# A change to a kernel

A Trainium2 kernel in raw Bass for eight cores. Each change is traced through the code before it is run; then its result is given, and at the end why.

## The inputs

From the reference program:

~~~python
D_MODEL = 1024
BATCH = 8
SEQ = 2048
DEPTH = 1
DEC_BATCH = 128
DEC_SEQ = 1
PAST_LEN = 16384
PAGE_SIZE = 128
LRU_WIDTH = 768
N_LRU_BLOCKS = 6
LRU_BLOCK = LRU_WIDTH // N_LRU_BLOCKS
LRU_CONV = 4
LRU_C = 8.0
SC_WIDTH = 768
SC_GROUPS = 6
SC_CONV = 3
N_MEM = 256
XA_HEADS = 4
XA_HEAD_DIM = 128
XA_WIDTH = XA_HEADS * XA_HEAD_DIM
N_BRANCH = 3
EPS = 1e-6
IN_COLS = 2 * LRU_WIDTH + 4 * SC_WIDTH + 2 * XA_WIDTH + N_BRANCH * D_MODEL
SPLIT_POINTS = (
    LRU_WIDTH,
    2 * LRU_WIDTH,
    2 * LRU_WIDTH + SC_WIDTH,
    2 * LRU_WIDTH + 2 * SC_WIDTH,
    2 * LRU_WIDTH + 3 * SC_WIDTH,
    2 * LRU_WIDTH + 4 * SC_WIDTH,
    2 * LRU_WIDTH + 4 * SC_WIDTH + XA_WIDTH,
    2 * LRU_WIDTH + 4 * SC_WIDTH + 2 * XA_WIDTH,
)
kernel_name = "hawk_shortconv_memxattn_step"
def setup_inputs(seed: int = 0) -> dict:
    key = jax.random.key(seed)
    ks = jax.random.split(key, 32)
    f32 = jnp.float32
    nrm = lambda k, shape, s: (jax.random.normal(k, shape, f32) * s)
    x_prompt = nrm(ks[0], (BATCH, SEQ, D_MODEL), 1.0)
    x_sample = nrm(ks[1], (DEC_BATCH, DEC_SEQ, D_MODEL), 1.0)
    cache_mem_k = nrm(ks[2], (DEPTH, DEC_BATCH, N_MEM, XA_HEADS, XA_HEAD_DIM), 1.0)
    cache_mem_v = nrm(ks[3], (DEPTH, DEC_BATCH, N_MEM, XA_HEADS, XA_HEAD_DIM), 1.0)
    state_lru_h = nrm(ks[4], (DEPTH, DEC_BATCH, LRU_WIDTH), 0.5)
    state_lru_conv = nrm(ks[5], (DEPTH, DEC_BATCH, LRU_CONV - 1, LRU_WIDTH), 1.0)
    state_sconv = nrm(ks[6], (DEPTH, DEC_BATCH, SC_CONV - 1, SC_WIDTH), 1.0)
    mem_prompt = nrm(ks[7], (BATCH, N_MEM, D_MODEL), 1.0)
    norm_g = 1.0 + nrm(ks[8], (DEPTH, D_MODEL), 0.02)
    mem_norm_g = 1.0 + nrm(ks[9], (DEPTH, D_MODEL), 0.02)
    w_in = nrm(ks[10], (DEPTH, D_MODEL, IN_COLS), D_MODEL ** -0.5)
    lru_conv_w = nrm(ks[11], (DEPTH, LRU_CONV, LRU_WIDTH), LRU_CONV ** -0.5)
    lru_conv_b = nrm(ks[12], (DEPTH, LRU_WIDTH), 0.01)
    lru_wa = nrm(ks[13], (DEPTH, N_LRU_BLOCKS, LRU_BLOCK, LRU_BLOCK), LRU_BLOCK ** -0.5)
    lru_ba = nrm(ks[14], (DEPTH, LRU_WIDTH), 0.01)
    lru_wx = nrm(ks[15], (DEPTH, N_LRU_BLOCKS, LRU_BLOCK, LRU_BLOCK), LRU_BLOCK ** -0.5)
    lru_bx = nrm(ks[16], (DEPTH, LRU_WIDTH), 0.01)
    a_c = jax.random.uniform(ks[17], (DEPTH, LRU_WIDTH), f32, 0.9, 0.999)
    a0 = a_c ** (1.0 / LRU_C)
    lru_lambda = jnp.log(a0) - jnp.log1p(-a0)
    lru_wo = nrm(ks[18], (DEPTH, LRU_WIDTH, D_MODEL), LRU_WIDTH ** -0.5)
    sconv_w = nrm(ks[19], (DEPTH, SC_CONV, SC_WIDTH), SC_CONV ** -0.5)
    sconv_wo = nrm(ks[20], (DEPTH, SC_WIDTH, D_MODEL), SC_WIDTH ** -0.5)
    xa_wk = nrm(ks[21], (DEPTH, D_MODEL, XA_WIDTH), D_MODEL ** -0.5)
    xa_wv = nrm(ks[22], (DEPTH, D_MODEL, XA_WIDTH), D_MODEL ** -0.5)
    xa_wo = nrm(ks[23], (DEPTH, XA_WIDTH, D_MODEL), XA_WIDTH ** -0.5)
    w_out = nrm(ks[24], (DEPTH, D_MODEL, D_MODEL), D_MODEL ** -0.5)
    final_norm_g = 1.0 + nrm(ks[25], (D_MODEL,), 0.02)
    return {
        "x_prompt": x_prompt, "x_sample": x_sample,
        "cache_mem_k": cache_mem_k, "cache_mem_v": cache_mem_v,
        "state_lru_h": state_lru_h, "state_lru_conv": state_lru_conv,
        "state_sconv": state_sconv, "mem_prompt": mem_prompt,
        "norm_g": norm_g, "mem_norm_g": mem_norm_g, "w_in": w_in,
        "lru_conv_w": lru_conv_w, "lru_conv_b": lru_conv_b,
        "lru_wa": lru_wa, "lru_ba": lru_ba, "lru_wx": lru_wx, "lru_bx": lru_bx,
        "lru_lambda": lru_lambda, "lru_wo": lru_wo,
        "sconv_w": sconv_w, "sconv_wo": sconv_wo,
        "xa_wk": xa_wk, "xa_wv": xa_wv, "xa_wo": xa_wo,
        "w_out": w_out, "final_norm_g": final_norm_g,
    }
~~~

## The kernel

This version passes the check below. Parts that the changes do not touch are left out, as marked.

~~~python
import math
from contextlib import ExitStack
import numpy as np
import concourse.bass as bass
import concourse.mybir as mybir
from concourse.bass_utils import run_bass_kernel_spmd
F32 = mybir.dt.float32
BF16 = mybir.dt.bfloat16
AF = mybir.ActivationFunctionType
ALU = mybir.AluOpType
AX = mybir.AxisListType
NCORES = 8
T = 2048
TS = 16
TT = T + TS
D = 1024
KC = 8
W = 768
NCH = 6
NM = 256
XW = 512
# ... lines 22 to 26 left out
NU = 3
EV = 100
AB = 23.4
# ... lines 30 to 35 stand in the diff
C_LX, C_LG, C_SB, C_SCG, C_SH, C_SG, C_Q, C_QG, C_MG = 0, 768, 1536, 2304, 3072, 3840, 4608, 5120, 5632
class Tok:
    __slots__ = ("name", "w", "r", "alias", "rng", "group", "handle")
# ... lines 39 to 46 left out
class Stream:
    def __init__(self, key, sem):
        self.key = key
        self.sem = sem
# ... lines 51 to 53 left out
class Sched:
    def __init__(self, nc):
        self.nc = nc
        self.sems = {}
# ... lines 58 to 60 left out
    def add_stream(self, key, sem):
        self.sems[key] = sem
        self.streams[key] = Stream(key, sem)
    def add_dma_sem(self, key, sem):
        self.sems[key] = sem
        self.dma_cnt[key] = 0
    def _needs(self, st, reads, writes, dma=False):
# ... lines 68 to 94 left out
    def op(self, key, fns, reads, writes):
        st = self.streams[key]
        waits = self._needs(st, reads, writes)
        st.cnt += 1
        sems, sem = self.sems, st.sem
        def run(eng):
            for k, v in waits:
                eng.wait_ge(sems[k], v)
            for f in fns:
                ins = f(eng)
# ... lines 105 to 111 stand in the diff
        sems = self.sems
        def run(eng):
# ... lines 114 to 120 stand in the diff
        self._done((semkey, self.dma_cnt[semkey]), reads, writes)
    def finish(self, block):
        for k, v in self.stored.items():
            if self.streams["sp"].seen.get(k, 0) < v:
                self.streams["sp"].ops.append(lambda e, k=k, v=v: e.wait_ge(self.sems[k], v))
        ss = self.streams
        def mk(key):
            def body(eng):
# ... lines 129 to 136 left out
class Ring:
    def __init__(self, name, aps, toks, sem=None):
# ... lines 139 to 141 left out
        self.sem = sem
# ... lines 143 to 163 left out
class Handle:
    __slots__ = ("ring", "phys", "left", "tok", "last", "size")
# ... lines 166 to 171 left out
        self.tok = Tok(ring.name, handle=self)
    @property
    def ap(self):
        if self.size == 2:
# ... lines 176 to 182 stand in the diff
LN = frozenset((6,))
class Graph:
    def __init__(self):
        self.tasks = []
# ... lines 187 to 192 stand in the diff
        out = set()
        if mine[0] is None:
            return out
        for o, tasks in self.touch.items():
# ... lines 197 to 200 left out
            if any(a and b and a[0] < b[1] and b[0] < a[1] for a in mine for b in theirs):
                out.update(tasks)
        return out
    def _add(self, eng, dur, fns, reads, writes, prio, tset=None, dma=None):
# ... lines 205 to 210 stand in the diff
                t.hs.append(k.handle)
                k.handle.left += 1
        preds = set()
        for k in t.reads:
            if k in self.lw:
                preds.add(self.lw[k])
        for k in t.writes:
# ... lines 218 to 230 left out
        t.preds = preds
        t.npred = len(preds)
        t.succ = []
        t.pf = 0.0
        t.start = None
        t.xgate = []
# ... lines 237 to 240 left out
    def pe(self, fns, n, reads, writes, prio, hold=()):
        t = self._add("pe", n, fns, reads, writes, prio)
        for h in hold:
            t.hs.append(h)
            h.left += 1
        return t
    def act(self, fn, n, reads, writes, prio, tset=None, ptr=0, psum=False):
        return self._add("act", (n + (200 if psum else 245) + 110 * ptr) / 1200.0, [fn], reads, writes, prio, tset)
    def dve(self, fn, n, reads, writes, prio, mode=1.0):
        return self._add("dve", (n / mode + 180) / 960.0, [fn], reads, writes, prio)
    def after(self, t, p):
        if p is not t and p not in t.preds:
            t.preds.add(p)
            t.npred += 1
# ... lines 255 to 263 stand in the diff
        for t in self.tasks:
            for h in t.hs:
                users.setdefault(h, []).append(t)
# ... lines 267 to 273 left out
        for t in self.tasks:
# ... lines 275 to 278 left out
            for h in t.hs:
                if h.ring.name != "psum" or users[h][0] is not t:
                    continue
                for c in users[h]:
                    if c.eng != "pe":
                        t.etset = t.etset or c.tset
                        t.gate += [p for p in c.preds if p not in users[h] and not after(p, t, set())]
    def run(self, S, verbose=False):
# ... lines 287 to 293 stand in the diff
            if t.npred == 0:
                ready[t.eng].append(t)
        left = len(self.tasks)
        log = []
        while left:
# ... lines 299 to 347 left out
            dur = t.dur
            if t.tset is not None:
# ... lines 350 to 352 left out
                else:
                    curset = t.tset
                    dur += 1.29
            end = start + dur
            t.start = start
            free[t.eng] = end
# ... lines 359 to 368 stand in the diff
                if h.left == 0:
                    for i in range(h.phys, h.phys + h.size):
                        h.ring.busy[i] = False
                        h.ring.avail[i] = h.last
            for s in t.succ:
                s.npred -= 1
                if s.pf < fin:
                    s.pf = fin
                if s.npred == 0:
                    ready[s.eng].append(s)
            left -= 1
            log.append((start, end, t))
            mp = lambda k: [k] if k.handle is None else k.handle.ring.toks[k.handle.phys:k.handle.phys + k.handle.size]
            reads, writes = [m for k in t.reads for m in mp(k)], [m for k in t.writes for m in mp(k)]
            if t.dma is not None:
                pairs, _, sem = t.dma
# ... lines 385 to 391 stand in the diff
        for t in self.tasks:
            t.preds = t.preds
        self.span = max(e for _, e, _ in log)
# ... lines 395 to 397 left out
def build_program(verbose=False):
    nc = bass.Bass("TRN2", target_bir_lowering=False)
    def din(name, shape):
        return nc.dram_tensor(name, shape, F32, kind="ExternalInput").ap()
# ... lines 402 to 411 left out
    st_lc = din("st_lc", [TS, 3 * W])
    st_sc = din("st_sc", [TS, 2 * W])
    w_in = din("w_in", [IN_COLS // 128, 128, D])
    lru_wab = din("lru_wab", [128, 2 * NCH * 128])
    lru_wo = din("lru_wo", [8, 128, W])
    sconv_wo = din("sconv_wo", [8, 128, W])
    xa_wk = din("xa_wk", [128, KC * XW])
    xa_wv = din("xa_wv", [128, KC * XW])
# ... lines 420 to 425 stand in the diff
    o_pv = dout("o_pv", [NM, XW])
    o_T = dout("o_T", [128, NCH * 54])
    o_lc = dout("o_lc", [TS, 2 * W])
    o_sc = dout("o_sc", [TS, W])
    es = ExitStack()
    with es:
        def sb(name, shape, dt):
            return es.enter_context(nc.sbuf_tensor(name, shape, dt))
# ... lines 434 to 437 left out
        class Mem:
            def __init__(self, name, off, n, dt):
                self.name, self.off, self.n, self.dt = name, off, n, dt
                nb = n * (4 if dt == F32 else 2)
                assert off % 4 == 0 and nb % 4 == 0 and off + nb <= RB, (name, off, nb)
                self.rng = (off, off + nb)
                a = R[:, off // 4:(off + nb) // 4]
                self.ap = a if dt == F32 else a.bitcast(BF16)
                state["g"] += 1
                self.group = state["g"]
                self.t = self.tok()
            def tok(self, name=None):
                t = Tok(name or self.name, self.rng, self.group)
                for o in ranged:
                    if o.group != t.group and o.rng[0] < t.rng[1] and t.rng[0] < o.rng[1]:
                        o.alias.append(t)
                        t.alias.append(o)
                ranged.append(t)
                return t
# ... lines 457 to 466 left out
        gA = m_gA.ap.rearrange("p (k t) -> p k t", k=NCH)
# ... lines 468 to 475 left out
        m_SIT = alloc("SIT", 36 * TS, F32)
# ... lines 477 to 483 left out
        ident, identb, onesb, pT, dv, stat = m_ident.ap, m_identb.ap, m_ones.ap, m_pT.ap, m_dv.ap, m_stat.ap
        SIT = m_SIT.ap.rearrange("p (a b) -> p a b", a=36)
        SO = m_SO.ap.rearrange("p (a b) -> p a b", a=NCH)
# ... lines 487 to 495 left out
        m_xc = front("xc", TT, F32)
# ... lines 497 to 507 left out
        m_a2 = side("a2", 0, TT, F32)
# ... lines 509 to 516 left out
        S = Sched(nc)
        G = Graph()
        for k in ["pe", "act", "dve", "pool", "sp"]:
            S.add_stream(k, es.enter_context(nc.semaphore("s_" + k)))
        def dsem(k):
            S.add_dma_sem(k, es.enter_context(nc.semaphore("d_" + k)))
            return k
        def ring(name, mems, dma=False):
            if dma:
                for i in range(len(mems)):
                    dsem(f"{name}{i}")
# ... lines 528 to 546 left out
        dsem("par")
        G.dma("sp", [(pT, par[:, :])], 42000, [], [m_pT.t], -99.5, "par")
        def wload(ap, prio):
            k = ap.shape[1] // 128
            hw = Handle(w2ring if 2 <= state["nw"] < 6 else wring)
            G.dma("pool", [(lambda: hw.ap[:, 0:k * 128], ap)], k * 65536, [], [hw.tok], prio, None)
            state["nw"] += 1
            if "pre" in state:
                G.after(G.tasks[-1], state["pre"])
            return hw, (lambda i: hw.ap[:, i * 128:(i + 1) * 128])
        def w_in_cols(c0):
            return w_in[c0 // 128]
        def unit(lhs, nk, rhs, u, reads, prio, hold=()):
            ps = Handle(PS)
            def mm(k, b):
# ... lines 562 to 568 stand in the diff
        def cols(arr2d, u, off=0):
            return arr2d[:, off + u * UW: off + (u + 1) * UW].rearrange("p (b c) -> p b c", b=2)
        def usl(u):
            return utoks(u * UW, (u + 1) * UW)
        class Piece:
# ... lines 574 to 579 left out
            def dst(self, arr2d, off=0):
# ... lines 581 to 583 left out
        def proj(c0, prio, lead=30.0, hold=((), (), ())):
            hw, lhs = pre.pop(c0) if c0 in pre else wload(w_in_cols(c0), prio - lead)
            return [unit(lhs, KC, uT, u, [hw.tok] + usl(u), prio + 2.4 * u, hold[u]) for u in range(NU)]
        def pieces(c0, prio, split):
            if not split:
                return [Piece(u * UW, UW, ps) for u, ps in enumerate(proj(c0, prio))]
            hw, lhs = pre.pop(c0) if c0 in pre else wload(w_in_cols(c0), prio - 30)
            out = []
            for i, (g0, g1) in enumerate(GROUPS):
                ps = Handle(PS, 1)
                cuts = list(range(g0, g1, 128)) + [g1] if i < BYTILE else [g0, g1]
                for a, b in zip(cuts, cuts[1:]):
                    def mm(k, a=a, b=b, g0=g0, ps=ps):
                        return lambda e: e.matmul(ps.ap[:, a - g0:b - g0], lhs(k), uT[:, k, a:b], start=(k == 0), stop=(k == KC - 1))
# ... lines 598 to 611 left out
        m_mnT = side("mnT", 20640, KC * NM, BF16)
        mnT = m_mnT.ap.rearrange("p (k t) -> p k t", k=KC)
        m_junk = Mem("junk", m_xcb.off, 1026, BF16)
        t_uT = [m_uT.tok(f"uT{i}") for i in range(17)]
        t_mn = [m_mnT.tok(f"mn{i}") for i in range(2)]
        def utoks(c0, c1):
# ... lines 618 to 634 stand in the diff
                G.dve(scale, 1024, [x_.tok, t_st[ti]], [xn_.tok], prio, mode=1.5)
            else:
                G.pool(scale, 1.1, [x_.tok, t_st[ti]], [xn_.tok], prio)
            def tr(kc):
                return lambda e: e.transpose(ps.ap.bitcast(BF16)[:, kc * 128:kc * 128 + nr],
                                             xn_.ap[0:nr, kc * 128:(kc + 1) * 128], identb[0:nr, 0:nr])
            t_tr.append(G.pe([tr(kc) for kc in range(KC)], 0.65, [xn_.tok, m_identb.t], [ps.tok], prio))
            G.dve(lambda e: e.tensor_tensor(
                out=dst, in0=ps.ap.bitcast(BF16)[:, 0:1024].rearrange("p (k t) -> p k t", k=KC)[:, :, 0:nr],
                in1=gcols.unsqueeze(2).to_broadcast([128, KC, nr]), op=ALU.mult), KC * nr,
                [ps.tok, m_pT.t], [tdst], prio)
            return x_.tok
        first = [C_Q, C_Q + 128, C_Q + 256, C_Q + 384, C_LG, C_SG, C_LX, C_SB, C_LG + 128, C_SCG, C_SH, C_SG + 128, C_LX + 128]
# ... lines 648 to 653 stand in the diff
                    G.after(G.tasks[-1], t_rs[i - 1])
                w_toks.append(hw.tok)
                last = G.tasks[-1]
# ... lines 657 to 665 stand in the diff
        G.after(t, t_xd[15])
        t_dram = [Tok(f"dram{i}") for i in range(8)]
        t = G.dma("sp", [(o_lc[:, :], st_lc[:, W:3 * W]), (o_sc[:, :], st_sc[:, W:2 * W])], 150000, [], [t_dram[0]], 30, "out", True)
# ... lines 669 to 671 left out
        SITn = SIT.rearrange("p (n s) b -> p n s b", s=6)
        m_tmp = Mem("pretmp", PERM + 1792, NCH * TS, F32)
        tmp = m_tmp.ap.rearrange("p (n b) -> p n b", n=NCH)
        for (dst, mdst, first, taps) in ((preA, m_preA, bc(40), [(0, 16), (1, 22), (2, 28)]), (preB, m_preB, None, [(4, 64), (5, 70)])):
# ... lines 676 to 692 left out
        lxp, xc, xcb, thr, thi, a2 = m_lxp.ap, m_xc.ap, m_xcb.ap, m_thr.ap, m_thi.ap, m_a2.ap
        scg, cy, cinp = m_scg.ap, m_scg.ap, m_cinp.ap
        t_gA = [[m_gA.tok(f"gA{n}_{u}") for u in range(NU)] for n in range(NCH)]
        t_gB = [[m_gB.tok(f"gB{n}_{u}") for u in range(NU)] for n in range(NCH)]
        t_lx = [m_lxp.tok(f"lx{u}") for u in range(NU)]
        t_lx0 = m_lxp.tok("lxpad")
        t_ci = [m_cinp.tok(f"ci{u}") for u in range(NU)]
        t_ci0 = m_cinp.tok("cipad")
        t_sc = [m_scg.tok(f"scg{u}") for u in range(NU)]
        t_thr = [m_thr.tok(f"thr{u}") for u in range(NU)]
        t_thi = [m_thi.tok(f"thi{u}") for u in range(NU)]
        t_xcP, t_xcS = m_xc.tok("xcP"), m_xc.tok("xcS")
        t_SO = m_SO.tok("SO")
        dsem("wab")
        t = G.dma("pool", [(m_wab.ap, lru_wab[:, :])],
              800000, [], [m_wab.t], 5, "wab")
        G.after(t, t_rs[16])
        def branch_A_lg(n, P):
            for p in pieces(C_LG + n * 128, P, n == 0):
                G.act(lambda e, p=p: e.activation(out=p.dst(gA[:, n]), in_=p.src(), func=AF.Silu), p.n,
                      [p.tok], [t_gA[n][u] for u in p.us], P - EV + p.u, SILU, psum=True)
        def branch_A_lx(n, P):
# ... lines 715 to 720 stand in the diff
            for k in range(1, 4):
                G.dve(lambda e, k=k: e.scalar_tensor_tensor(out=xc[:, 0:T], in0=lxp[:, k:k + T], scalar=cw(k), in1=xc[:, 0:T],
# ... lines 723 to 730 stand in the diff
            for gi, (dst, tdst, bcol) in enumerate(((thr, t_thr, 12 + n), (thi, t_thi, 18 + n))):
                for u in range(NU):
                    ps = unit(lambda k, gi=gi: wab[:, gi, n, :], 1, xcb3, u, [m_wab.t, m_xcb.t], P + u + 3 * gi)
                    G.act(lambda e, ps=ps, dst=dst, u=u, bcol=bcol: e.activation(
# ... lines 735 to 740 stand in the diff
                  t_thr + [m_dv.t], t_thr, P, EXP, ptr=2)
            G.dve(lambda e: e.scalar_tensor_tensor(out=thi, in0=thi, scalar=1.0, in1=xc, op0=ALU.add, op1=ALU.mult), TT,
                  t_thi + [t_xcP, t_xcS], t_thi, P)
            G.dve(lambda e: e.tensor_scalar(out=a2, in0=a2, scalar1=1.0 - 2.0 ** -24, scalar2=None, op0=ALU.min), TT, [m_a2.t], [m_a2.t],
                  P, mode=2)
            G.act(lambda e: e.activation(out=a2, in_=a2, func=AF.Ln, scale=-0.25, bias=cst[:, 1:2]), TT, [m_a2.t, m_cst.t], [m_a2.t],
# ... lines 747 to 762 stand in the diff
                      [p.tok], [t_gB[n][u] for u in p.us], P - EV + p.u, SILU, psum=True)
        def branch_B_sb(n, P):
            for u, ps in enumerate(proj(C_SB + n * 128, P)):
                G.dve(lambda e, ps=ps, u=u: e.tensor_tensor(out=cols(gB[:, n], u), in0=pv(ps), in1=cols(gB[:, n], u), op=ALU.mult), UW,
                      [ps.tok, t_gB[n][u]], [t_gB[n][u]], P - EV + u)
        def branch_B_c(n, P):
            G.dve(lambda e: e.memset(cinp[:, 0:2], 0.0), 2, [], [t_ci0], P - 20)
# ... lines 770 to 778 stand in the diff
            for k in (1, 2):
                G.dve(lambda e, k=k: e.scalar_tensor_tensor(out=cy[:, 0:T], in0=cinp[:, k:k + T], scalar=sw(k), in1=cy[:, 0:T],
                                                            op0=ALU.mult, op1=ALU.add), T, [t_ci0] + t_ci + t_sc, t_sc, P + 4)
            G.dve(lambda e: e.scalar_tensor_tensor(out=cy[:, T:TT], in0=cinp[:, 2 + T:2 + TT], scalar=sw(2), in1=preB[:, n, :],
# ... lines 783 to 790 stand in the diff
        m_kT = side("kT", 20576, 4 * NM, BF16)
        m_vb = side("vb", 22624, 2 * XW, BF16)
        kT = m_kT.ap.rearrange("p (k t) -> p k t", k=4)
        vb = m_vb.ap.rearrange("p (k t) -> p k t", k=2)
        for k in ("wk", "wv"):
            dsem(k)
        def kv(P):
            pss = []
            for (m, src, sem) in ((m_wk, xa_wk, "wk"), (m_wv, xa_wv, "wv")):
                v = m.ap.rearrange("p (k c) -> p k c", k=KC)
                G.dma("pool", [(m.ap, src[:, :])], 2097152, [], [m.t], P - 20, sem)
                ps = Handle(PS)
                for mc in range(2):
                    def mm(k, mc=mc, v=v, ps=ps):
                        return lambda e: e.matmul(ps.ap[:, mc * 512:(mc + 1) * 512], mnT[:, k, mc * 128:(mc + 1) * 128], v[:, k, :],
                                                  start=(k == 0), stop=(k == KC - 1))
# ... lines 807 to 821 left out
        qs = m_qs.ap
# ... lines 823 to 828 left out
        OGB = [0, 512, 1024, 1536, T, TT]
        def ogt(hd, c0, c1):
            return [t_og[hd][i] for i in range(5) if OGB[i] < c1 and c0 < OGB[i + 1]]
        def heads_q(hd, P):
            for p in pieces(C_Q + hd * 128, P, True):
                c = p.c0
                G.act(lambda e, p=p: e.copy(out=p.dst(og[:, hd]), in_=p.src()), p.n, [p.tok], ogt(hd, c, c + p.n), P - EV + p.u, psum=True)
# ... lines 836 to 841 stand in the diff
                      [t_og[i][4] for i in range(4)], [m_tq.t], P)
            ps = Handle(PS, 1)
            G.pe([lambda e: e.transpose(ps.ap.bitcast(BF16)[:, 0:128], m_tq.ap, identb)], 0.1, [m_tq.t, m_identb.t], [ps.tok], P)
            G.dve(lambda e: e.tensor_copy(qs, ps.ap.bitcast(BF16)[:, 0:128]), 128, [ps.tok], [m_qs.t], P)
        def attend(hd, P):
            sg_ = Handle(sgring)
            for u, ps in enumerate(proj(C_QG + hd * 128, P)):
                G.act(lambda e, ps=ps, u=u: e.activation(out=cols(sg_.ap, u), in_=pv(ps), func=AF.Silu), UW,
                      [ps.tok], [sg_.tok], P - EV + u, SILU, psum=True)
            G.dve(lambda e: e.tensor_copy(sgs[:, hd, :], sg_.ap[:, T:TT]), 16, [sg_.tok], [m_sgs.t], P)
            P += 6.79
# ... lines 853 to 858 stand in the diff
                    return lambda e: e.matmul(ps.ap[:, mc * 512:(mc + 1) * 512], kT[:, hd, mc * 128:(mc + 1) * 128],
                                              og[:, hd, c0:c0 + 512], start=True, stop=True)
                G.pe([s1(mc) for mc in range(2)], 0.45, [m_kT.t, t_q], [ps.tok], P1, [pe_])
# ... lines 862 to 873 left out
                G.dve(lambda e, ps2=ps2, rd_=rd_: e.tensor_tensor(out=rd_.ap, in0=ps2.ap[:, 0:512], in1=rd_.ap, op=ALU.mult), 512,
                      [ps2.tok, rd_.tok], [rd_.tok], P1 - 20)
                G.dve(lambda e, rd_=rd_, c0=c0: e.tensor_tensor(out=og[:, hd, c0:c0 + 512], in0=rd_.ap, in1=sg_.ap[:, c0:c0 + 512],
                                                                op=ALU.mult), 512, [rd_.tok, sg_.tok], [t_q], P1)
        pos = 0.0
# ... lines 879 to 884 stand in the diff
            step(heads_q, hd)
# ... lines 886 to 897 stand in the diff
                step(attend, n - 1, d=14.6)
            if n + 1 < NCH:
                step(branch_A_lg, n + 1)
# ... lines 901 to 923 left out
        def sample_scores(P, dP):
            kring, prring = ring("Kb", m_Kb, True), ring("prod", [m_prod])
            Sall, sm = m_Sall.ap, m_sm.ap
            for s in range(TS):
# ... lines 928 to 933 left out
                G.dve(lambda e, s=s, pr_=pr_: e.tensor_reduce(out=Sall[:, s * 8:(s + 1) * 8], in_=pr_.ap.rearrange("p (m d) -> p m d", m=8),
                                                              axis=AX.X, op=ALU.add), 1024, [pr_.tok], [m_Sall.t], P1)
            P2 = P + TS * dP
            dsem("sall")
# ... lines 938 to 956 left out
        def sample_values(P, dP):
# ... lines 958 to 960 left out
            for r in range(4):
# ... lines 962 to 968 left out
                def mm(c, g, r=r, vs=vs, ps=ps):
                    return lambda e: e.matmul(ps.ap[32 * g:32 * g + 32, 0:512], Pm[:, c, r * 4 + g, :],
                                              vs[g].ap[:, c * 512:(c + 1) * 512], start=(c == 0), stop=(c == 1))
# ... lines 972 to 989 left out
        dsem("wo")
# ... lines 991 to 994 left out
        def fix_samples(P):
            ps = Handle(PS, 1)
            for j in range(NJS):
                hw, lhs = wload(xwo[j], P - 30)
                G.pe([lambda e, j=j, k=k, lhs=lhs: e.matmul(ps.ap[:, j * TS:(j + 1) * TS], lhs(k), og[:, k, T:TT], start=(k == 0), stop=(k == 3))
                      for k in range(4)], 0.25, [hw.tok] + [t_og[hd][4] for hd in range(4)], [ps.tok], P)
            G.dve(lambda e: e.scalar_tensor_tensor(out=thS, in0=thS, scalar=1.0, in1=ps.ap[:, 0:NJS * TS].rearrange("p (j b) -> p j b", j=NJS),
                                                   op0=ALU.add, op1=ALU.mult), NJS * TS, [ps.tok, m_thS.t], [m_thS.t], P)
            tm = [t_mT[j][2] for j in range(NJS)]
            G.dve(lambda e: e.tensor_tensor(out=mT[:, 0:NJS, T:TT], in0=acS, in1=thS, op=ALU.add), NJS * TS, [m_thS.t, m_acS.t] + tm, tm, P)
        b3 = lambda a: a.rearrange("p (b c) -> p b c", b=2)
# ... lines 1006 to 1018 stand in the diff
                for u in range(NU):
                    th_ = ths[u]
# ... lines 1021 to 1028 left out
                    dst = acc if xi == 0 else th_
                    G.dve(lambda e, zp=zp, th_=th_, dst=dst: e.scalar_tensor_tensor(
                        out=b3(dst.ap), in0=b3(th_.ap), scalar=1.0, in1=pv(zp), op0=ALU.add, op1=ALU.mult), UW,
                        [th_.tok, zp.tok], [dst.tok], Px - 20)
                    if xi == 1:
                        G.pool(lambda e, acc=acc, th_=th_: e.tensor_tensor(out=acc.ap, in0=acc.ap, in1=th_.ap, op=ALU.add), 1.6,
                               [acc.tok, th_.tok], [acc.tok], Px)
                        if u == 2 and j < NJS:
                            G.pool(lambda e, acc=acc, j=j: e.tensor_copy(acS[:, j, :], acc.ap[:, UW - TS:UW]), 0.2, [acc.tok], [m_acS.t], Px)
                    elif xi == 2:
                        G.pool(lambda e, acc=acc, th_=th_, u=u, j=j: e.tensor_tensor(
# ... lines 1040 to 1045 stand in the diff
        PF = PM + 8 * 36
        m_xa = [Mem(f"xa{i}", m_og.off + i * 4096, 1024, F32) for i in range(4)]
        m_xc = [Mem(f"xg{i}", m_gB.off + i * 4096, 1024, F32) for i in range(6)]
        m_yr = [Mem(f"yr{i}", m_uT.off + i * 4096, 1024, F32) for i in range(6)]
        m_fgb = Mem("fgb", m_uT.off + 6 * 4096, 1024, F32)
        m_jk = Mem("jk", m_uT.off + 7 * 4096, 512, F32)
        m_fgs = Mem("fgs", m_uT.off + 7 * 4096 + 2048, 256, F32)
# ... lines 1053 to 1058 left out
        for k in ("fgb", "fgs", "xs4", "ys4"):
            dsem(k)
# ... lines 1061 to 1066 left out
        def power(col, prio, src=None, other=None):
# ... lines 1068 to 1075 left out
        def tile_mm(ti, b, ap):
            c0 = ti * 128
            return [lambda e, k=k: e.matmul(ap(), mT[:, k, c0:c0 + 128], wo[:, k, b * 512:(b + 1) * 512],
                                            start=(k == 0), stop=(k == KC - 1)) for k in range(KC)]
        def tile_reads(c0, c1):
            return [t_mT[j][u] for j in range(8) for u in range(NU) if u * UW < c1 and c0 < (u + 1) * UW] + t_wo
        def whole_tile(ti, P, last):
# ... lines 1083 to 1089 stand in the diff
            if last is not None and ti < 13:
                G.after(last, res)
            G.act(lambda e: e.activation(out=m_jk2.ap, in_=y_.ap, func=AF.Square, scale=RS, accum_out=stat[:, col:col + 1]), 1024 + 225,
                  [y_.tok], [m_jk2.t, t_st[col]], P)
            power(col, P - 10)
            parts = 2 if ti == 14 else 1
            for b in range(parts):
                h = slice(b * 1024 // parts, (b + 1) * 1024 // parts)
                fin = G.dve(lambda e, h=h: e.scalar_tensor_tensor(
# ... lines 1099 to 1102 left out
        def sample_tile(P, last):
# ... lines 1104 to 1124 left out
            fin = G.dve(lambda e: e.scalar_tensor_tensor(out=ys4, in0=ys4, scalar=stat[:, col:col + 1], in1=m_fgs.ap, op0=ALU.mult,
# ... lines 1126 to 1128 left out
        def last_tile(ti, P, last):
            x_, yl, yg = Handle(xaring if ti % 10 < 4 else xgring), m_yl.ap, m_yg.ap
# ... lines 1131 to 1147 left out
            G.dve(lambda e: e.tensor_scalar(out=yg[:, 512:1024], in0=yg[:, 512:1024], scalar1=rs, scalar2=None, op0=ALU.mult), 512,
                  [tg_[1], t_st[38]], [tg_[1]], P)
            for b in (1, 0):
                h = slice(b * 512, (b + 1) * 512)
                G.dma("sp", [(y_p[ti * 128:(ti + 1) * 128, h], yg[:, h])], 262144, [tg_[b]], [], P, "yl" + str(b), True)
        dsem("yl0")
        dsem("yl1")
# ... lines 1155 to 1160 stand in the diff
                last_tile(ti, P, last)
            else:
                last = whole_tile(ti, P, last)
        G.run(S, verbose)
        S.finish(block)
# ... lines 1166 to 1173 left out
def kernel(x_prompt, x_sample, cache_mem_k, cache_mem_v, state_lru_h, state_lru_conv, state_sconv, mem_prompt,
# ... lines 1175 to 1177 left out
    def rows(a, width):
        a = f(a)
        k, n = a.shape[0] // 128, a.shape[1] // width
        return f(a.reshape(k, 128, n, width).transpose(2, 1, 0, 3).reshape(n, 128, k * width))
    shared = {
        "par": f(np.concatenate([np.asarray(a).reshape(-1, 128) for a in (
            norm_g[0], mem_norm_g[0], lru_conv_w[0], lru_conv_b[0], lru_ba[0], lru_bx[0], lru_lambda[0], sconv_w[0])]).T),
# ... lines 1185 to 1191 stand in the diff
        sl = slice(c * TS, (c + 1) * TS)
        m = dict(shared)
        m["xp"] = f(x_prompt[c])
        m["xs"] = f(np.asarray(x_sample)[sl, 0, :])
        m["xs_q"] = f(np.concatenate([x_prompt[c, T - TS:], np.asarray(x_sample)[sl, 0, :]]).reshape(2 * TS, 4, 256).transpose(1, 0, 2)).reshape(128, 256)
        m["memp"] = f(mem_prompt[c])
        m["ck"] = f(np.asarray(cache_mem_k)[0, sl].reshape(TS, 2, TS, 8, 4, 128).transpose(2, 1, 0, 4, 3, 5)).reshape(TS, 128, 1024)
# ... lines 1199 to 1204 left out
        in_maps.append(m)
    nc = _get_program()
    res = run_bass_kernel_spmd(nc, in_maps, core_ids=list(range(NCORES)))
    rs = res.results
    cat = lambda k: np.concatenate([np.asarray(r[k]) for r in rs], axis=0)
    y_prompt = np.stack([np.asarray(r["y_p"]) for r in rs], axis=0).astype(np.float32)
    y_sample = cat("y_s").reshape(NCORES, 4, 2, TS, 256)[:, :, 1].transpose(0, 2, 1, 3).reshape(NCORES * TS, 1, D).astype(np.float32)
# ... lines 1212 to 1219 stand in the diff
~~~

## The check

Each version is built for the chip and then run in the instruction-level simulator with its race detector on. The run must end, and the outputs must be finite and agree with the reference within bounds. A version can fail by a data race, a semaphore race, a deadlock, NaN or inf, wrong values, a read of memory that it has not written, or a refusal by the build. The simulator fills memory that was never written with NaN and refuses most reads of bytes that still belong to an earlier tile.

## Change 1, to the kernel above

~~~diff
--- before.py
+++ after.py
@@ -30,6 +30,7 @@
 KVP = 16.23
 LEAD = 3
 WARM = 96
+TURN = range(5, 16)
 RS = 1.0 / math.sqrt(1024)
 GROUPS = ((0, 384), (384, 768), (768, 1152), (1152, 1536), (1536, 1792), (1792, 2064))
 BYTILE = 3
@@ -105,7 +106,7 @@
             ins.then_inc(sem, 1)
         st.ops.append(run)
         self._done((key, st.cnt), reads, writes)
-    def dma(self, key, semkey, pairs, reads, writes, stores):
+    def dma(self, key, semkey, pairs, reads, writes, stores, turn=False):
         st = self.streams[key]
         waits = self._needs(st, reads, writes, True)
         self.dma_cnt[semkey] += 16 * len(pairs)
@@ -114,7 +115,10 @@
             for k, v in waits:
                 eng.wait_ge(sems[k], v)
             for out, in_ in pairs:
-                eng.dma_start(out=out, in_=in_).then_inc(sems[semkey], 16)
+                if turn:
+                    eng.dma_start(out=out, in_=in_, transpose=True).then_inc(sems[semkey], 16)
+                else:
+                    eng.dma_start(out=out, in_=in_).then_inc(sems[semkey], 16)
         st.ops.append(run)
         if stores:
             self.stored[semkey] = self.dma_cnt[semkey]
@@ -176,7 +180,8 @@
             return self.ring.wide[self.phys // 2]
         return self.ring.aps[self.phys]
 class Task:
-    __slots__ = ("i", "eng", "dur", "fns", "reads", "writes", "prio", "hs", "tset", "npred", "succ", "pf", "dma", "preds", "start", "gate", "etset", "xgate", "stores")
+    __slots__ = ("i", "eng", "dur", "fns", "reads", "writes", "prio", "hs", "tset", "npred", "succ", "pf", "dma", "preds", "start", "gate", "etset", "xgate", "stores", "key", "turn")
+SHIFT = {}
 EXP = frozenset((0, 6))
 SILU = frozenset((18,))
 TANH = frozenset((0, 18))
@@ -187,6 +192,7 @@
         self.lw = {}
         self.lr = {}
         self.touch = {}
+        self.tag = ""
     def _shared(self, k):
         me = k.handle.ring if k.handle is not None else k
         mine = [t.rng for t in me.toks] if k.handle is not None else [k.rng]
@@ -205,6 +211,8 @@
         t = Task()
         t.i = len(self.tasks)
         t.eng, t.dur, t.fns, t.reads, t.writes, t.prio, t.tset, t.dma = eng, dur, fns, list(reads), list(writes), prio, tset, dma
+        t.key = f"{self.tag}.{eng}"
+        t.prio += SHIFT.get(t.key, 0.0)
         t.hs = []
         for k in t.reads + t.writes:
             if k.handle is not None and k.handle not in t.hs:
@@ -255,9 +263,10 @@
             p.succ.append(t)
     def pool(self, fn, dur, reads, writes, prio):
         return self._add("pool", dur, [fn], reads, writes, prio)
-    def dma(self, q, pairs, nbytes, reads, writes, prio, sem, stores=False):
+    def dma(self, q, pairs, nbytes, reads, writes, prio, sem, stores=False, turn=False):
         t = self._add(q, (0.65 if q == "pool" else 0.45) * len(pairs), None, reads, writes, prio, dma=(pairs, nbytes, sem))
         t.stores = stores
+        t.turn = turn
         return t
     def _gates(self):
         users = {}
@@ -287,7 +296,7 @@
         self._gates()
         free = {e: 0.0 for e in ("pe", "act", "dve", "pool", "sp")}
         busy = dict.fromkeys(free, 0.0)
-        dmafree = {"sw": 0.0, "hw": 0.0}
+        dmafree = {"pool": 0.0, "sp": 0.0, "act": 0.0}
         curset = None
         ready = {e: [] for e in free}
         for t in self.tasks:
@@ -359,10 +368,15 @@
             busy[t.eng] += dur
             fin = end + 0.15
             if t.dma is not None:
-                q, o = ("sw", "hw") if t.eng == "pool" else ("hw", "sw")
-                rate = 155e3 if start < 58.0 else 280e3
-                dmafree[q] = max(dmafree[q], end + 0.8) + t.dma[1] / rate
-                fin = dmafree[q] + 2.3
+                q = t.eng
+                if q == "act":
+                    dmafree[q] = end + 2.5
+                elif start < 58.0:
+                    dmafree[q] = max(dmafree[q], end + (2.9 if q == "pool" else 0.8)) + t.dma[1] / 155e3
+                else:
+                    f = max(dmafree["pool"], dmafree["sp"])
+                    dmafree["pool"] = dmafree["sp"] = (max(f, end + 0.8) + t.dma[1] / 280e3)
+                fin = dmafree[q] + 2.0
             for h in t.hs:
                 h.left -= 1
                 h.last = max(h.last, fin)
@@ -385,7 +399,7 @@
                 if sem is None:
                     h = (t.writes or t.reads)[0].handle
                     sem = h.ring.sem + str(h.phys)
-                S.dma(t.eng, sem, [(o() if callable(o) else o, i() if callable(i) else i) for o, i in pairs], reads, writes, t.stores)
+                S.dma(t.eng, sem, [(o() if callable(o) else o, i() if callable(i) else i) for o, i in pairs], reads, writes, t.stores, t.turn)
             else:
                 S.op(t.eng, t.fns, reads, writes)
         self.log = log
@@ -420,6 +434,7 @@
     xa_wo = din("xa_wo", [8, 128, XW])
     w_out = din("w_out", [D, D])
     final_norm_g = din("final_norm_g", [D])
+    norm_g1 = din("norm_g1", [D])
     y_p = dout("y_p", [T, D])
     y_s = dout("y_s", [128, 256])
     o_pk = dout("o_pk", [NM, XW])
@@ -562,7 +577,7 @@
                 c = u * UW + b * BLK
                 return lambda e: e.matmul(ps.ap[:, b * 512:b * 512 + BLK], lhs(k), rhs[:, k, c:c + BLK],
                                           start=(k == 0), stop=(k == nk - 1))
-            G.pe([mm(k, b) for k in range(nk) for b in range(2)], nk * 2 * 0.1465, reads, [ps.tok], prio, hold)
+            G.pe([mm(k, b) for k in range(nk) for b in range(2)], nk * 2 * 0.1457, reads, [ps.tok], prio, hold)
             return ps
         def pv(ps, n=BLK):
             return ps.ap.rearrange("p (b c) -> p b c", b=2)[:, :, 0:n]
@@ -618,17 +633,28 @@
             return [t_uT[i] for i in range(17) if i * 128 < c1 and c0 < min(TT, (i + 1) * 128)]
         t_st = [m_stat.tok(f"st{i}") for i in range(40)]
         t_rs, t_tr, t_xd = [], [], []
+        m_gbx = Mem("gbx", m_xc.off, 1024, F32)
+        gbx = m_gbx.ap
+        for k in ("gbx", "turn"):
+            dsem(k)
         def rstd(col, nr, prio):
             st = stat[0:nr, col:col + 1]
             t_rs.append(G.pool(lambda e: e.tensor_tensor(out=st, in0=st, in1=cst[0:nr, 2:3], op=ALU.pow), 0.55,
                                [t_st[col], m_cst.t], [t_st[col]], prio))
         def p0(ti, src, nr, dst, gcols, tdst, prio, wait):
+            G.tag = f"x{ti}"
             x_, xn_, ps = Handle(xring), Handle(xnring), Handle(PS, 1)
             t_xd.append(G.dma("sp", [(lambda: x_.ap[0:nr, 0:1024], src)], nr * 4096, wait, [x_.tok], prio, None))
             G.act(lambda e: e.activation(out=m_junk.ap[0:nr, 0:1025], in_=x_.ap[0:nr, 0:1025], func=AF.Square, scale=RS,
                                          accum_out=stat[0:nr, ti:ti + 1]), 1024 + 225,
                   [x_.tok, t_pad], [t_st[ti], m_junk.t], prio)
             rstd(ti, nr, prio)
+            if ti in TURN:
+                G.dve(lambda e: e.scalar_tensor_tensor(out=xn_.ap, in0=x_.ap[:, 0:1024], scalar=stat[:, ti:ti + 1], in1=gbx,
+                                                       op0=ALU.mult, op1=ALU.mult), 1024, [x_.tok, t_st[ti], m_gbx.t], [xn_.tok], prio)
+                G.dma("act", [(dst, lambda: xn_.ap.rearrange("p (k d) -> p k d", k=KC))], 262144, [xn_.tok], [tdst], prio, "turn", turn=True)
+                t_tr.append(G.tasks[-1])
+                return x_.tok
             scale = lambda e: e.tensor_scalar(out=xn_.ap[0:nr, :], in0=x_.ap[0:nr, 0:1024], scalar1=stat[0:nr, ti:ti + 1],
                                               scalar2=1.0, op0=ALU.mult, op1=ALU.mult)
             if ti % 2 == 0:
@@ -648,6 +674,7 @@
         pre, x_toks, w_toks = {}, [], []
         for i in range(17):
             while len(w_toks) < len(first) and len(w_toks) < i + LEAD:
+                G.tag = f"first{len(w_toks)}"
                 hw, lhs = wload(w_in_cols(first[len(w_toks)]), -200 + i)
                 pre[first[len(w_toks)]] = hw, lhs
                 if i > 0:
@@ -657,9 +684,13 @@
             nr = 128 if i < 16 else TS
             src = xp[i * 128:(i + 1) * 128, :] if i < 16 else xs[:, :]
             x_toks.append(p0(i, src, nr, uT[:, :, i * 128:i * 128 + nr], pT[:, 0:8], t_uT[i], -100 + i, []))
+            if i == 1:
+                G.tag = "gbx"
+                G.dma("sp", [(gbx, norm_g1.partition_broadcast(128))], 524288, [], [m_gbx.t], -97.5, "gbx")
         state["pre"] = last
         for i in range(2):
             p0(17 + i, memp[i * 128:(i + 1) * 128, :], 128, mnT[:, :, i * 128:(i + 1) * 128], pT[:, 8:16], t_mn[i], -80 + i, w_toks[-1:])
+        G.tag = "states"
         for k in ("sin", "out"):
             dsem(k)
         t = G.dma("sp", [(m_SIT.ap, st_T[:, :])], 294912, [], [m_SIT.t], 25, "sin")
@@ -715,6 +746,7 @@
             G.dve(lambda e: e.memset(lxp[:, 0:3], 0.0), 3, [], [t_lx0], P - 20)
             for p in pieces(C_LX + n * 128, P, n == 0):
                 G.act(lambda e, p=p: e.copy(out=p.dst(lxp, 3), in_=p.src()), p.n, [p.tok], [t_lx[u] for u in p.us], P - EV + p.u, psum=True)
+            G.tag = f"conv{n}"
             cw = lambda k: pT[:, 16 + k * 6 + n:17 + k * 6 + n]
             G.act(lambda e: e.activation(out=xc[:, 0:T], in_=lxp[:, 0:T], func=AF.Identity, scale=cw(0), bias=pT[:, 40 + n:41 + n]), T,
                   [t_lx0] + t_lx + [m_pT.t], [t_xcP], P + 2 - AB, ptr=2)
@@ -723,8 +755,7 @@
                                                             op0=ALU.mult, op1=ALU.add), T, [t_lx0] + t_lx + [t_xcP], [t_xcP], P + 2 - AB)
             G.dve(lambda e: e.scalar_tensor_tensor(out=xc[:, T:TT], in0=lxp[:, 3 + T:3 + TT], scalar=cw(3), in1=preA[:, n, :],
                                                    op0=ALU.mult, op1=ALU.add), TS, [t_lx[2], m_preA.t], [t_xcS], P + 2 - AB)
-            G.pool(lambda e: e.tensor_copy(SO[:, n, 0:3], lxp[:, T:T + 3]), 0.2, [t_lx[2]], [t_SO], P + 5)
-            G.pool(lambda e: e.tensor_copy(SO[:, n, 6:22], lxp[:, 3 + T:3 + TT]), 0.2, [t_lx[2]], [t_SO], P + 5)
+            G.dve(lambda e: e.tensor_copy(SO[:, n, 0:19], lxp[:, T:3 + TT]), 19, [t_lx[2]], [t_SO], P + 2 - AB)
             G.act(lambda e: e.copy(out=xcb, in_=xc), TT, [t_xcP, t_xcS], [m_xcb.t], P + 3 - AB)
         def branch_A_gates(n, P):
             xcb3 = xcb.unsqueeze(1)
@@ -735,6 +766,7 @@
                         out=cols(dst, u), in_=pv(ps), func=AF.Tanh, scale=0.5, bias=dv[:, bcol:bcol + 1]), UW,
                         [ps.tok, m_dv.t], [tdst[u]], P - EV + u, TANH, ptr=1, psum=True)
             P = P - 4 - AB
+            G.tag = f"rec{n}"
             G.act(lambda e: e.activation(out=a2, in_=thr, func=AF.Exp, scale=dv[:, 6 + n:7 + n], bias=dv[:, 6 + n:7 + n]), TT,
                   t_thr + [m_dv.t], [m_a2.t], P, EXP, ptr=2)
             G.act(lambda e: e.activation(out=thr, in_=thr, func=AF.Exp, scale=dv[:, n:n + 1], bias=dv[:, n:n + 1]), TT,
@@ -747,16 +779,15 @@
                   P, LN, ptr=1)
             G.act(lambda e: e.activation(out=a2, in_=a2, func=AF.Exp, scale=0.5), TT, [m_a2.t], [m_a2.t], P, LN)
             G.dve(lambda e: e.tensor_tensor(out=thi, in0=thi, in1=a2, op=ALU.mult), TT, t_thi + [m_a2.t], t_thi, P)
-            G.dve(lambda e: e.tensor_tensor_scan(out=xc[:, 0:T], data0=thr[:, 0:T], data1=thi[:, 0:T], initial=0.0,
-                                                 op0=ALU.mult, op1=ALU.add), T, t_thr + t_thi, [t_xcP], P, mode=0.5)
-            G.dve(lambda e: e.tensor_tensor(out=xc[:, T:TT], in0=thr[:, T:TT], in1=SIT[:, n * 6 + 3, :], op=ALU.mult), TS,
-                  [t_thr[2], m_SIT.t], [t_xcS], P)
-            G.dve(lambda e: e.tensor_tensor(out=xc[:, T:TT], in0=xc[:, T:TT], in1=thi[:, T:TT], op=ALU.add), TS,
-                  [t_thi[2], t_xcS], [t_xcS], P)
-            G.dve(lambda e: e.tensor_tensor(out=gA[:, n, :], in0=xc, in1=gA[:, n, :], op=ALU.mult), TT,
-                  [t_xcP, t_xcS] + t_gA[n], t_gA[n], P)
-            G.pool(lambda e: e.tensor_copy(SO[:, n, 3:4], xc[:, T - 1:T]), 0.2, [t_xcP], [t_SO], P + 5)
-            G.pool(lambda e: e.tensor_copy(SO[:, n, 22:38], xc[:, T:TT]), 0.2, [t_xcS], [t_SO], P + 5)
+            G.dve(lambda e: e.tensor_tensor_scan(out=a2[:, 0:T], data0=thr[:, 0:T], data1=thi[:, 0:T], initial=0.0,
+                                                 op0=ALU.mult, op1=ALU.add), T, t_thr + t_thi, [m_a2.t], P, mode=0.5)
+            G.dve(lambda e: e.tensor_tensor(out=a2[:, T:TT], in0=thr[:, T:TT], in1=SIT[:, n * 6 + 3, :], op=ALU.mult), TS,
+                  [t_thr[2], m_SIT.t], [m_a2.t], P)
+            G.dve(lambda e: e.tensor_tensor(out=a2[:, T:TT], in0=a2[:, T:TT], in1=thi[:, T:TT], op=ALU.add), TS,
+                  [t_thi[2], m_a2.t], [m_a2.t], P)
+            G.dve(lambda e: e.tensor_tensor(out=gA[:, n, :], in0=a2, in1=gA[:, n, :], op=ALU.mult), TT,
+                  [m_a2.t] + t_gA[n], t_gA[n], P)
+            G.dve(lambda e: e.tensor_copy(SO[:, n, 19:36], a2[:, T - 1:TT]), 17, [m_a2.t], [t_SO], P)
         def branch_B_sg(n, P):
             for p in pieces(C_SG + n * 128, P, n == 0):
                 G.act(lambda e, p=p: e.activation(out=p.dst(gB[:, n]), in_=p.src(), func=AF.Silu), p.n,
@@ -770,9 +801,11 @@
             for u, ps in enumerate(proj(C_SCG + n * 128, P)):
                 G.act(lambda e, ps=ps, u=u: e.copy(out=cols(scg, u), in_=pv(ps)), UW, [ps.tok], [t_sc[u]], P - EV + u, psum=True)
             P += 7.02
+            G.tag = f"sh{n}"
             for u, ps in enumerate(proj(C_SH + n * 128, P)):
                 G.dve(lambda e, ps=ps, u=u: e.tensor_tensor(out=cols(cinp, u, 2), in0=pv(ps), in1=cols(scg, u), op=ALU.mult), UW,
                       [ps.tok, t_sc[u]], [t_ci[u]], P - EV + u)
+            G.tag = f"sconv{n}"
             sw = lambda k: pT[:, 64 + k * 6 + n:65 + k * 6 + n]
             G.act(lambda e: e.activation(out=cy[:, 0:T], in_=cinp[:, 0:T], func=AF.Copy, scale=sw(0)), T,
                   [t_ci0] + t_ci + [m_pT.t], t_sc, P + 4, ptr=1)
@@ -783,8 +816,7 @@
                                                    op0=ALU.mult, op1=ALU.add), TS, [t_ci[2], m_preB.t, t_sc[2]], [t_sc[2]], P + 4)
             G.dve(lambda e: e.tensor_tensor(out=gB[:, n, :], in0=cy, in1=gB[:, n, :], op=ALU.mult), TT,
                   t_sc + t_gB[n], t_gB[n], P + 4)
-            G.pool(lambda e: e.tensor_copy(SO[:, n, 4:6], cinp[:, T:T + 2]), 0.2, [t_ci[2]], [t_SO], P + 8)
-            G.pool(lambda e: e.tensor_copy(SO[:, n, 38:54], cinp[:, 2 + T:2 + TT]), 0.2, [t_ci[2]], [t_SO], P + 8)
+            G.dve(lambda e: e.tensor_copy(SO[:, n, 36:54], cinp[:, T:2 + TT]), 18, [t_ci[2]], [t_SO], P + 4)
         m_wk = side("wk", 0, 4096, BF16)
         m_wv = side("wv", 8192, 4096, BF16)
         m_kvo = [side("kvo0", 0, 1024, F32), side("kvo1", 4096, 1024, F32)]
@@ -836,6 +868,7 @@
             if hd < 3:
                 return
             P += 8
+            G.tag = "qs"
             tq = m_tq.ap.rearrange("p (c b h) -> p c b h", c=2, h=4)
             for c in range(2):
                 G.dve(lambda e, c=c: e.tensor_copy(tq[:, c].rearrange("p b h -> p h b"), og[:, :, T:TT]), 64,
@@ -853,6 +886,7 @@
             for tb in range(4):
                 c0 = tb * 512
                 P1 = P + tb * 8.55
+                G.tag = f"att{hd}{tb}"
                 ps, ps2, pe_, rd_ = Handle(PS), Handle(PS), Handle(pering), Handle(rdring)
                 t_q = t_og[hd][tb]
                 def s1(mc, ps=ps, c0=c0):
@@ -879,6 +913,7 @@
         PC = 7.27
         def step(f, *a, d=PC):
             nonlocal pos
+            G.tag = f.__name__.replace("branch_", "") + str(a[0])
             f(*a, pos)
             pos += d
         for hd in range(4):
@@ -886,12 +921,14 @@
         step(branch_A_lg, 0)
         step(branch_B_sg, 0)
         step(branch_A_lx, 0)
+        G.tag = "kv"
         kv(pos + KVP)
         pos += 17.88
         for n in range(NCH + 1):
             if n > 0:
                 step(branch_B_sb, n - 1)
             if n < NCH:
+                G.tag = f"gates{n}"
                 branch_A_gates(n, pos + 10.73)
                 pos += 2.03
             if 1 <= n < 5:
@@ -1006,13 +1043,16 @@
         for j in range(8):
             P = PM + j * 36
             if j == 0:
+                G.tag = "scores"
                 sample_scores(P, 8.0)
             if j == 4:
+                G.tag = "values"
                 sample_values(P - 5, 2.5)
             accs = [Handle(accring) for _ in range(NU)]
             for xi, x in enumerate((0, 1, 2) if j < 7 else (2, 1, 0)):
                 garr, nk, wsrc, tg = srcs[x]
                 Px = P + xi * 12
+                G.tag = f"merge{j}{x}"
                 ths = [Handle(thring) for _ in range(NU)]
                 pg = proj(C_MG + x * 1024 + j * 128, Px, hold=[(t,) for t in ths])
                 hw, lhs = wload(wsrc[j], Px + 5 - 30)
@@ -1040,6 +1080,7 @@
                             out=mT[:, j, u * UW:(u + 1) * UW], in0=acc.ap, in1=th_.ap, op=ALU.add), 1.6,
                             [acc.tok, th_.tok], [t_mT[j][u]], Px)
             if j == NJS:
+                G.tag = "fix"
                 fix_samples(P + 6)
                 for jo in range(8):
                     G.dma("pool", [(wo[:, jo, :], w_out[jo * 128:(jo + 1) * 128, :])], 524288, [], [t_wo[jo]], P + 20 + 5 * jo, "wo")
@@ -1083,7 +1124,7 @@
             x_, y_, ps = Handle(xaring if ti % 10 < 4 else xgring), Handle(yrring), Handle(PS)
             col = 20 + ti
             tile_in(ti, x_)
-            G.pe([f for b in range(2) for f in tile_mm(ti, b, lambda b=b: ps.ap[:, b * 512:(b + 1) * 512])], 3.46,
+            G.pe([f for b in range(2) for f in tile_mm(ti, b, lambda b=b: ps.ap[:, b * 512:(b + 1) * 512])], 3.45,
                  tile_reads(ti * 128, ti * 128 + 128), [ps.tok], P)
             res = G.dve(lambda e: e.scalar_tensor_tensor(out=y_.ap, in0=ps.ap, scalar=0.5, in1=x_.ap, op0=ALU.mult, op1=ALU.add), 1024,
                         [ps.tok, x_.tok], [y_.tok], P - 20)
@@ -1155,6 +1196,7 @@
         last = None
         for i, ti in enumerate((0, 1, 2, 16, 3, 4, 5, 6, 7, 8, 9, 10, 11, 12, 13, 14, 15)):
             P = PF + i * 3.5
+            G.tag = f"final{i}"
             if ti == 16:
                 last = sample_tile(P, last)
             elif ti == 15:
@@ -1185,7 +1227,7 @@
         "w_in": rows(w_in[0], 128),
         "lru_wab": f(np.concatenate([np.asarray(lru_wa[0]).transpose(1, 0, 2), np.asarray(lru_wx[0]).transpose(1, 0, 2)], axis=1)).reshape(128, 2 * W),
         "lru_wo": rows(lru_wo[0], 128), "sconv_wo": rows(sconv_wo[0], 128), "xa_wk": rows(xa_wk[0], XW)[0],
-        "xa_wv": rows(xa_wv[0], XW)[0], "xa_wo": rows(xa_wo[0], 128), "w_out": f(w_out[0]), "final_norm_g": f(final_norm_g),
+        "xa_wv": rows(xa_wv[0], XW)[0], "xa_wo": rows(xa_wo[0], 128), "w_out": f(w_out[0]), "final_norm_g": f(final_norm_g), "norm_g1": f(norm_g[0]),
     }
     in_maps = []
     for c in range(NCORES):
@@ -1212,8 +1254,8 @@
     p_mk = np.stack([np.asarray(r["o_pk"]) for r in rs], axis=0).reshape(1, NCORES, NM, 4, 128).astype(np.float32)
     p_mv = np.stack([np.asarray(r["o_pv"]) for r in rs], axis=0).reshape(1, NCORES, NM, 4, 128).astype(np.float32)
     ot = np.stack([np.asarray(r["o_T"]).reshape(128, NCH, 54).transpose(2, 1, 0).reshape(54, W) for r in rs], axis=0).astype(np.float32)
-    p_lc, p_h, p_sc = ot[None, :, 0:3], ot[None, :, 3], ot[None, :, 4:6]
-    s_h = ot[:, 22:38].reshape(1, NCORES * TS, W)
-    s_lc = np.concatenate([cat("o_lc").reshape(NCORES * TS, 2, W), ot[:, 6:22].reshape(NCORES * TS, 1, W)], axis=1)[None].astype(np.float32)
+    p_lc, p_h, p_sc = ot[None, :, 0:3], ot[None, :, 19], ot[None, :, 36:38]
+    s_h = ot[:, 20:36].reshape(1, NCORES * TS, W)
+    s_lc = np.concatenate([cat("o_lc").reshape(NCORES * TS, 2, W), ot[:, 3:19].reshape(NCORES * TS, 1, W)], axis=1)[None].astype(np.float32)
     s_sc = np.concatenate([cat("o_sc").reshape(NCORES * TS, 1, W), ot[:, 38:54].reshape(NCORES * TS, 1, W)], axis=1)[None].astype(np.float32)
     return (y_prompt, y_sample, p_mk, p_mv, p_h, p_lc, p_sc, s_h, s_lc, s_sc)
~~~

### Trace

1. Hunks in order.
- `TURN = range(5, 16)`: x tiles 5 to 15 take a new path.
- `Sched.dma` and `Graph.dma` gain `turn`, which issues `dma_start(..., transpose=True)`.
- `Task` gains `key` and `turn`. `SHIFT` is empty and `G.tag` lines only name tasks.
- The cost model changes (`dmafree` per queue, `fin`, 0.1457, 3.45), so the emitted order changes.
- New input `norm_g1`, shape [1024], fed from `norm_g[0]`.
- `m_gbx`: 4096 bytes at `m_xc.off`. New semaphores `gbx` and `turn`.
- `p0` for ti in TURN: a DVE scale into `xn_`, then an ACT-queue transpose DMA into `uT[:, :, i*128:i*128+128]` on `turn`.
- After tile 1, an SP DMA broadcasts `norm_g1` into `gbx`.
- `branch_A_lx`: two Pool copies become one DVE copy into `SO[:, n, 0:19]`.
- `branch_A_gates`: the scan and sample steps write `a2` instead of `xc`. One copy goes to `SO[:, n, 19:36]`.
- `branch_B_c`: one copy into `SO[:, n, 36:54]`.
- The host unpacks `o_T` with new columns.

2. Do the model hunks break the scheduler? `t.prio += SHIFT.get(t.key, 0.0)` adds 0. `dmafree` has keys pool, sp and act, the three queues used. `t.turn` is read only under `if t.dma is not None`, and `Graph.dma` always sets it. Waits come from `S._needs` in emission order, so a new order yields its own waits. Nothing fails here.

3. Who writes `gbx` before its first read? The DMA is added at `i == 1` with writes `[m_gbx.t]`. The first reader is tile 5, with reads `[x_.tok, t_st[ti], m_gbx.t]`, so `lw` gives it the DMA as predecessor. `gbx` carries one DMA, so the wait is `gbx >= 16`, a full count. The bytes overlap `m_xc`, and `Mem.tok` links tokens of other groups whose ranges overlap. The tokens `t_xcP` and `t_xcS` are made later and join the alias list of `m_gbx.t`. The first `xc` write also follows all `lx` pieces, which read every `uT` tile and so follow the scales of tiles 5 to 15. 2064 × 4 = 8256 bytes in `xc` cover 4096. That overlap is ordered.

4. Are the values of the new path right? The old path gives uT[d, k, t] = x[t, k·128+d] · rstd[t] · g[k·128+d], with g from `pT[:, 0:8]`. The new DVE op computes (x · stat) · gbx along the free axis, so g is applied before the transpose and rounded once to bf16. All three SBUF operands start at partition 0 and nr = 128 for tiles 5 to 15. The source view is [128 tokens, 8, 128] and `dst` is [128, 8, 128], so a per-k transpose gives the same layout.

5. Is the transpose legal? The Trainium skill, DMA: Bandwidth & Descriptors, asks for an SP or ACT queue, an SBUF destination, a 2-byte dtype, a partition count that is a multiple of 16 and 32-byte alignment. The queue is `act`, both sides are bf16 in SBUF, and 128 partitions qualify. The k stride of `uT` is 2064 × 2 = 4128 = 129 × 32 bytes. The tile offset is 256·i bytes. The base of `m_uT` is left out. All transposes come from one queue, so no second transposing stream exists. How the builder reads a three-dimensional transpose pattern is not printed, and the Trainium skill does not say.

6. The unused handle. `ps = Handle(PS, 1)` is still built for TURN tiles, but no task names it, so `left` stays 0 and no task claims a bank for it. `t_tr` receives the DMA task in place of a PE task.

7. The semaphore `turn`. All eleven transposes pass the fixed name `"turn"`, not `None`, so they do not get a per-slot semaphore. `self.dma_cnt[semkey] += 16 * len(pairs)` and `self._done((semkey, self.dma_cnt[semkey]), ...)` record a rising value. If they are emitted in tile order:
- tile 5 records 16, tile 6 records 32;
- tile 10 records 96;
- tile 15 records 176.

Readers wait for the value of the tile they need. With `GROUPS[1] = (384, 768)` and `1 < BYTILE`, the cuts are 384, 512, 640, 768. The matmuls on columns 640:768 read tile 5 and need `turn >= 16`. Group 2 needs 32, 48 and 64 for tiles 6, 7 and 8. The DVE scale that reuses an `xnring` slot also waits on an intermediate value.

8. Does anything hold transpose 6 until transpose 5 has landed? Transpose 6 reads its own `xn_` handle and writes `t_uT[6]`. Transpose 5 reads another handle and writes `t_uT[5]`. The printed lines give them no common token. `Sched.dma` collects waits only from `self._needs(st, reads, writes, True)`, which is not given `semkey`. The body of `_needs` and the size of `xnring` are left out. With more than one slot, scale 6 fills a different slot and waits on nothing from `turn`. ACT then issues transpose 6 after the DVE count alone.

The Trainium skill, DMA: Bandwidth & Descriptors, states that HWDGE completion is not first-in-first-out per issuing engine. It also states that with two DMAs in flight on one semaphore, the later one's per-engine increments can fill the count the earlier one is waited on by. So `turn >= 16` on PE can be met by a mix of increments from transposes 5 and 6. The same holds for each pair up to 14 and 15. Only the wait for 176 is unambiguous. The nearby x loads avoid this through `h.ring.sem + str(h.phys)`. This suspicion stays open as a semaphore race, with a stale read of `uT` as its consequence.

9. The `SO` layout.
- `lxp[:, T:3+TT]` has 19 columns: 3 prompt tail values (lxp is padded by 3) and then 16 samples. The host takes `0:3` and `3:19`.
- `a2[:, T-1:TT]` has 17 columns, landing at 19:36. The host takes 19 and `20:36`.
- `cinp[:, T:2+TT]` has 18 columns, landing at 36:54. The host takes `36:38` and `38:54`.

All 54 columns are written per n. The writes name `t_SO` as the removed Pool copies did, and the removed copies carried only reads of tokens that the new copies also read.

10. The move to `a2`. The scan names `m_a2.t` as a write and comes after `thi = thi * a2`, which reads it, so the old contents are consumed first. Columns 0:T come from the scan and T:TT from the two sample ops. `gA` and the `SO` copy read `m_a2.t`. The next `Exp` into `a2` writes the same token and so follows both readers. The last reader of `xc` is now `(thi + 1) * xc`, listed with `t_xcP` and `t_xcS`, so the next conv write waits for it. These hunks are consistent.

11. Weighing. Steps 2 to 4, 9 and 10 close. Step 5 meets every stated rule, and a refusal would rest on unprinted builder behaviour. Step 8 is the fault the printed lines show: eleven DMAs share `turn`, intermediate counts are waited on, and no printed wait separates the issues. It is met early, at the first wait for tile 5. The forecast is a semaphore race on `turn`.

Verdict before the run: it fails with a semaphore race (chance of passing: 27 in 100).

### Result

The version failed with a semaphore race.

~~~text
SemaphoreRace: PE (I-946) waits for semaphore $130 d_turn >= 16, which can be met by Activation (I-6189) (incremented it to 16) and also by Activation (I-6193) (incremented it to 32): on hardware the wait may pass after either.
~~~

## Trying a fix

Step 8 found this fault. `$130 d_turn >= 16` is tile 5's wait on PE (I-946); Activation's I-6189 and I-6193 are two transposes whose increments nothing orders. One repair is one semaphore per transpose in flight; naming it by `ti` avoids relying on the unprinted `xnring` size.

~~~diff
--- before.py
+++ after.py
@@ -636,5 +636,5 @@
         m_gbx = Mem("gbx", m_xc.off, 1024, F32)
         gbx = m_gbx.ap
-        for k in ("gbx", "turn"):
+        for k in ["gbx"] + [f"turn{i}" for i in TURN]:
             dsem(k)
         def rstd(col, nr, prio):
@@ -653,5 +653,5 @@
                 G.dve(lambda e: e.scalar_tensor_tensor(out=xn_.ap, in0=x_.ap[:, 0:1024], scalar=stat[:, ti:ti + 1], in1=gbx,
                                                        op0=ALU.mult, op1=ALU.mult), 1024, [x_.tok, t_st[ti], m_gbx.t], [xn_.tok], prio)
-                G.dma("act", [(dst, lambda: xn_.ap.rearrange("p (k d) -> p k d", k=KC))], 262144, [xn_.tok], [tdst], prio, "turn", turn=True)
+                G.dma("act", [(dst, lambda: xn_.ap.rearrange("p (k d) -> p k d", k=KC))], 262144, [xn_.tok], [tdst], prio, f"turn{ti}", turn=True)
                 t_tr.append(G.tasks[-1])
                 return x_.tok
~~~

Each of `turn5` to `turn15` carries one DMA, so every wait is for the full count of 16 and no other transpose can meet it. The patch adds ten semaphores; `$130` leaves room below 256 unless the left-out rings take far more than likely. The larger risk is a second fault that the race hid: the layout of the three-dimensional transpose, or an alias around `gbx`. Both looked sound in the trace, so a pass is likely. Chance of passing: 82 in 100.

The patched version passed the check.

The pass confirms that one semaphore per transpose cures the race, and that the simulator gives right values for the three-dimensional transpose; the patched version was not run on a chip. The patch makes no transpose wait for another, beyond the reuse of an `xnring` slot; ten more semaphores are spent. "Both looked sound in the trace" is too strong: step 5 left the pattern open. That the wait is tile 5's rests on emission order, and the room below 256 on left-out rings.

## Why change 1 failed

The deciding rule is in the Trainium skill, DMA: Bandwidth & Descriptors: each engine that a DMA uses posts its own increment, so of two DMAs in flight on one semaphore the later one can fill the count meant for the earlier. Before the change, `uT` was filled from PSUM by a DVE operation, with no DMA count to wait for.

On a chip, the page reports stale partitions measured on trn2 in this pattern, so the matmul could read `uT` columns before they land (not run).

The trace in hindsight. Step 8 decided it, building on the counts of step 7. One sentence of step 9 is false: the removed `SO` copies in `branch_A_gates` read `t_xcP` and `t_xcS`, while the new copy reads `m_a2.t`. This does no harm, because the scan and sample results now lie in `a2`, as step 10 traces.

Step 8 rested on left-out lines, the body of `_needs` and the size of `xnring`; the message settles that no wait separates the first two transposes issued. Step 7 assumed emission in tile order, which the message does not confirm. Step 5 left open the base of `m_uT` and the three-dimensional transpose pattern; the patched version keeps both and passes, which settles them for the check but says nothing about the chip. The trace named no second fault, and the run shows none.

To carry over. When a change adds several DMAs under one fixed semaphore name and readers wait on intermediate counts, check whether each later DMA is ordered after the completion of the DMAs that a wait counts, or after the wait itself. If it is ordered after neither, add that order or give the DMAs in flight together separate semaphores.
